# A change to a kernel

A Trainium2 kernel in raw Bass. Each change is traced through the code before it is run; then its result is given, and at the end why.

## The inputs

From the reference program:

~~~python
D_MODEL = 1024
BATCH = 1
SEQ = 256
DEPTH = 2
POOL_WINDOWS = (2, 4, 8, 16)
N_POOL_GROUPS = len(POOL_WINDOWS)
POOL_WIDTH = D_MODEL // 2
POOL_GROUP = POOL_WIDTH // N_POOL_GROUPS
RET_HEADS = 4
RET_QK_DIM = 64
RET_V_DIM = 128
RET_WIDTH = RET_HEADS * RET_V_DIM
RET_CHUNK = 128
ROPE_BASE = 10000.0
AB_SPLITS = (POOL_WIDTH,
             POOL_WIDTH + RET_HEADS * RET_QK_DIM,
             POOL_WIDTH + 2 * RET_HEADS * RET_QK_DIM,
             POOL_WIDTH + 2 * RET_HEADS * RET_QK_DIM + RET_WIDTH)
AB_IN = POOL_WIDTH + 2 * RET_HEADS * RET_QK_DIM + 2 * RET_WIDTH
AB_OUT_IN = POOL_WIDTH + RET_WIDTH
HGRN_HEADS = 8
HGRN_EXPAND = 128
HGRN_FDIM = HGRN_HEADS * HGRN_EXPAND
HGRN_V_DIM = D_MODEL // HGRN_HEADS
HGRN_CHUNK = 32
C_SPLITS = (HGRN_FDIM, 2 * HGRN_FDIM, 2 * HGRN_FDIM + D_MODEL)
C_IN = 2 * HGRN_FDIM + 2 * D_MODEL
PEER_HEADS = 8
PEER_NKEYS = 128
PEER_EXPERTS = PEER_NKEYS * PEER_NKEYS
PEER_KEY_DIM = 256
PEER_HALF = PEER_KEY_DIM // 2
def setup_inputs(seed=0):
    out = dict(first_inputs(seed))
    for name, value in second_inputs(seed + 1).items():
        if name != "x":
            out[name + "_2"] = value
    return out
def setup_inputs(seed=0):
    import zlib
    import numpy as np
    out = dict(_drawn_inputs(seed))
    spreads = {}
    factors = {'pool_scale': 3.306, 'ret_norm_g': 3.698, 'hgrn_norm_g': 4.118}
    for name, (base, spread) in spreads.items():
        noise = np.random.default_rng([zlib.crc32(name.encode()), seed]).standard_normal(out[name].shape)
        drawn = base * np.exp(spread * noise) if base else spread * noise
        out[name] = jnp.asarray(drawn.astype(out[name].dtype))
    for name, factor in factors.items():
        out[name] = (out[name] * factor).astype(out[name].dtype)
    return out
~~~

## The kernel

This version passes the check below. Parts that the changes do not touch are left out, as marked.

~~~python
from contextlib import ExitStack
import numpy as np
import concourse.bass as bass
from concourse import mybir
F32 = mybir.dt.float32
F32R = mybir.dt.float32r
BF16 = mybir.dt.bfloat16
FP16 = mybir.dt.float16
U32 = mybir.dt.uint32
ALU = mybir.AluOpType
ACT = mybir.ActivationFunctionType
AX = mybir.AxisListType.X
P = 128
D = 1024
DC = D // P
T = 256
NT = T // P
META = 16
TM = T + META
SLOTS = 3
# ... lines 21 to 23 left out
KEYS = 128
TOPK = 16
EARLY = KEYS // 2
# ... lines 27 to 29 left out
SELS = HEADS * TOPK
# ... lines 31 to 37 left out
VREST = KEYS - BATCHES
assert BATCHES == KEYS - EARLY and HEAD > SLOTS and HEAD % 2 == 0 and EXP_AT % UNROLL == 0 and VREST % SLOTS == 1
# ... lines 40 to 48 left out
RMS_EPS = 1e-6
STREAM = [("ab_in", 8, "col"), ("ab_wide", 8, "wide"), ("ab_out", 8, "row"),
          ("wq0", HP, "col"), ("u0", KEYS, "col"), ("v0", KEYS, "row"),
          ("c_in", 16, "col"), ("c_wide", 8, "wide"), ("c_gate", 8, "col"), ("c_out", 8, "row"),
          ("wq1", HP, "col"), ("u1", KEYS, "col"), ("v1", KEYS, "row"),
          ("s_in", 21, "col"), ("s_gate", 12, "wide"), ("s_conv", 12, "col"), ("s_out", 16, "row"),
# ... lines 55 to 61 stand in the diff
class Slab:
    def __init__(self, base, turn=None):
        self.base, self.turn = base, turn
    def __add__(self, n):
        return Slab(self.base + n, self.turn)
    def __sub__(self, n):
        return Slab(self.base - n, self.turn)
    @property
    def slot(self):
        return self.base % SLOTS
    def index(self, less=0):
        n = self.base - less
        return n if self.turn is None else self.turn * SLOTS + n
    def half(self):
        return self.base // 2 if self.turn is None else self.turn // 2 * SLOTS + self.base // 2
    def round(self, times=1, more=0):
        n = (self.base // SLOTS) * times + more
        return n if self.turn is None else self.turn * times + n
class Steps:
    def __init__(self, eng, sem):
        self.eng, self.sem, self.n = eng, sem, 0
    def do(self, ins):
        ins.then_inc(self.sem, 1)
        self.n += 1
    def join(self):
        self.eng.wait_ge(self.sem, self.n)
class Kernel:
    def __init__(self, nc, ctx, dram, out, stages):
        self.nc, self.d, self.out = nc, dram, out
        self.stages = stages
        self.first, self.kind, self.cols_before, self.rows_before = {}, [], [0], [0]
        self.count = {}
        for name, n, kind in STREAM:
            if STAGE_OF[name] not in stages:
# ... lines 96 to 108 left out
        def sem(name):
            self.sem_names.append(name)
            return ctx.enter_context(nc.semaphore(name))
# ... lines 112 to 114 left out
        self.x_hi = sb("x_hi", [P, DC, TM], F32R)
        self.x_lo = sb("x_lo", [P, DC, TM], F32R)
        self.h = sb("h_tok", [P, NT, D])
        self.big = sb("work", [P, KEYS * T])
# ... lines 119 to 122 left out
        self.pairs = sb("pairs_of_i1_i2", [P, 2, T, 2], FP16)
        self.i1, self.i2 = self.pairs[:, 0, :, :], self.pairs[:, 1, :, :]
        self.oh2_all = sb("gated_onehot_i2", [P, 2, PARTS, GB, EARLY], FP16)
        self.oh2 = self.oh2_all[:, :, :, :, :]
        self.mask2 = sb("mask_i2", [P, GB, EARLY], FP16)
# ... lines 128 to 131 left out
        self.ident = sb("ident", [P, P])
        self.iota_b = sb("iota_fp16", [P, P], FP16)
        self.small = sb("small", [P, 128])
# ... lines 135 to 137 left out
        self.load = [sem(f"slab_loaded{i}") for i in range(SLOTS)]
        self.hi = [sem(f"hi_ready{i}") for i in range(SLOTS)]
        self.lo = [sem(f"lo_ready{i}") for i in range(SLOTS)]
        self.used = sem("slab_used")
        self.evac = sem("column_evacuated")
# ... lines 143 to 148 stand in the diff
        self.h_part = sem("h_part_ready")
        self.tile_full = sem("tile_summed_in_psum")
        self.half_done = sem("half_of_slab_done")
        self.mean = sem("mean_ready")
        self.xt = sem("x_transposed")
        self.xhi = sem("x_hi_ready")
        self.x_ready = sem("x_ready")
# ... lines 156 to 162 left out
        self.meta = sem("meta_loaded")
# ... lines 164 to 187 left out
    def cols(self, s):
        n = self.cols_before[s.base]
        return n if s.turn is None else s.turn * SLOTS + n
    def after_s(self, name):
        return "s" in self.stages and self.stages.index("s") < self.stages.index(name)
    def rows_in_slot(self, s, more=0):
        n = sum(self.kind[m] == "row" for m in range(s.slot, s.base, SLOTS)) + more
        return n if s.turn is None else s.turn + n
    def rows(self, s, more=0):
        n = self.rows_before[s.base] + more
        return n if s.turn is None else s.turn * SLOTS + n
    def parts_before(self, stage):
        return 4 * self.stages.index(stage)
    def gates_before(self, layer, late):
        peers = sum(name[:4] == "peer" for name in self.stages[:self.stages.index(f"peer{layer}")])
# ... lines 203 to 212 left out
    def next(self, sem, n=1):
        self.skip(sem, n)
        self.eng.wait_ge(sem, self.seen[sem.name])
# ... lines 216 to 220 left out
NORMED = 6 * D
# ... lines 222 to 225 left out
KEYT = SCORES + NT * HP * KEYS
# ... lines 227 to 229 left out
assert KEYT + HP * KEYS <= KEYS * T
def view(t, at, *shape, p=P):
    n = int(np.prod(shape))
    v = t[0:p, at:at + n]
    if len(shape) == 1:
        return v
# ... lines 236 to 241 stand in the diff
    def __call__(self, *shape, p=P):
        v = view(self.k.big, self.at, *shape, p=p)
        self.at += int(np.prod(shape))
        assert self.at <= self.end, (self.at, self.end)
        return v
def slab_view(k, s):
    return (k.w_hi[s.slot][:, :].rearrange("p (c n) -> p c n", c=DC),
            k.w_lo[s.slot][:, :].rearrange("p (c n) -> p c n", c=DC))
def sync_program(k, sp):
    w = Waits(sp)
    def put(name, s, n):
        if s.turn is not None or s.base >= SLOTS:
            sp.wait_ge(k.lo[s.slot], s.round())
        src = k.d[name][:, n, :] if name[0] == "v" else k.d[name][n, :, :]
        sp.dma_start(k.ring[s.slot][:, :], src).then_inc(k.load[s.slot], 16)
    def stream(name, at=0, to=None):
        first = k.first[name]
        to = k.count[name] if to is None else to
        rounds = (to - at) // SLOTS
        if rounds > 1:
            with sp.Fori(0, rounds) as i:
                for p in range(SLOTS):
                    put(name, Slab(first + at + p, i), i * SLOTS + (at + p))
            at += rounds * SLOTS
        for n in range(at, to):
            put(name, Slab(first + n), n)
    def row(name, dst, i, sem):
        src = k.d[name][i:i + 1, :]
        sp.dma_start(dst, src.to_broadcast([P, src.shape[1]])).then_inc(sem, 16)
    def load(dst, name, i):
        sp.dma_start(dst, k.d[name]).then_inc(k.mload[i], 16)
    def params(stage, between=lambda: None):
        def one_row(src, dst, sem):
            row(*src[:1], dst, src[1], sem)
            between()
        def one(dst, name, i):
            load(dst, name, i)
            between()
        def norm(slot, gain, bias=None):
            one_row(gain, view(k.big, G_AT[slot], D), k.param[slot])
            if bias:
                one_row(bias, view(k.big, G_AT[slot] + D, D), k.param[slot])
        if stage == "ab":
            ab = MixAB(k)
            for dst, name in ((ab.cos, "cos"), (ab.sin, "sin"), (ab.count, "pool_count"), (ab.pool_w, "pool_w"),
                              (ab.pool_scale, "pool_scale"), (ab.decay, "ret_decay")):
                one(dst, name, 0)
            one_row(("ret_g", 0), ab.gain, k.mload[0])
            norm(0, ("ln_g", 0), ("ln_b", 0))
        elif stage == "peer0":
            norm(1, ("ln_g", 1), ("ln_b", 1))
        elif stage == "c":
            norm(2, ("ln_g", 2), ("ln_b", 2))
            c = MixC(k)
            one(c.bound, "hgrn_lb", 1)
            one(c.restart, "restart", 1)
            one(c.causal.bitcast(F32), "chunk_causal", 1)
            one(c.gain, "hgrn_g", 1)
        elif stage == "peer1":
            norm(1, ("ln_g", 3), ("ln_b", 3))
        elif stage == "s":
            s = MixS(k)
            sp.dma_start(s.meta, k.d["meta"]).then_inc(k.meta, 16)
            between()
            norm(2, ("g_mix", 0))
            norm(0, ("g_ffn", 0))
            for dst, name in s.loads():
                one(dst, name, 2)
            for dst, name in s.rows():
                one_row((name, 0), dst, k.mload[2])
        else:
            norm(1, ("g_final", 0))
    def peer(n):
        layer = int(k.stages[n][4])
        wq, at = f"wq{layer}", SLOTS + 1
        stream(wq, SLOTS if n == 0 else 0, at)
        if n:
            sp.wait_ge(k.h_part, k.parts_before(f"peer{layer}"))
        keys = view(k.big, KEYT, HP, KEYS)
        for quad in range(4):
            cut = slice(quad * 4, quad * 4 + 4)
            sp.dma_start(keys[:, cut, :], k.d["keys"][layer][:, cut, :]).then_inc(k.keys, 16)
            stream(wq, at, at + 3)
            at += 3
        stream(f"u{layer}")
        values, at = f"v{layer}", EARLY + 6
        stream(values, 0, at)
        read = Slab(k.first[values] + EARLY)
        sp.wait_ge(k.coef[read.slot], k.rows_in_slot(read, 1))
        def two_slabs():
            nonlocal at
            stream(values, at, at + 2)
            at += 2
# ... lines 335 to 347 stand in the diff
        calls += 1
# ... lines 349 to 356 stand in the diff
        else:
            for part in PARTS_OF[stage]:
                stream(f"{stage}_{part}", opened if n == 0 and part == "in" else 0)
    for t in range(NT):
        src = view(k.big, NORMED + t * D, D) if k.stages[-1] in ("s", "peer2") else k.h[:, t, :]
        for half in range(2):
            cut = slice(half * 512, (half + 1) * 512)
            sp.wait_ge(k.h_part, 4 * len(k.stages) - 3 + 2 * t + half)
            sp.dma_start(k.out[t * P:(t + 1) * P, cut], src[:, cut]).then_inc(k.stored, 16)
    sp.wait_ge(k.stored, 32 * NT)
def split_rest(k, eng, s):
    eng.wait_ge(k.hi[s.slot], s.round(1, 1))
    eng.tensor_tensor(k.w_lo[s.slot][:, :], k.ring[s.slot][:, :], k.w_hi[s.slot][:, :].bitcast(F32),
                      ALU.subtract).then_inc(k.lo[s.slot], 1)
def gpsimd_program(k, pool):
    def run(name, at, rounds):
        with pool.Fori(0, rounds) as i:
            for p in range(SLOTS):
                split_rest(k, pool, Slab(k.first[name] + at + p, i))
    def some(name, at, to):
        for n in range(at, to):
            split_rest(k, pool, Slab(k.first[name] + n))
# ... lines 379 to 381 left out
    def peer(layer):
        stage(f"wq{layer}", HP)
# ... lines 384 to 386 left out
    for name in k.stages:
        if name[:4] == "peer":
            peer(int(name[4]))
# ... lines 390 to 398 left out
class Tensor:
# ... lines 400 to 412 left out
    def features(self, s, n=T, fresh=False, at=0, bank=None):
        k = self.k
        bank = k.col[s.slot] if bank is None else bank
# ... lines 416 to 418 left out
        for c in range(DC):
            if fresh and c % 4 == 0:
                self.w.next(k.x_ready, 2)
            ins = self.split_matmuls(bank[:, 0:n], (hi[:, c, :], lo[:, c, :]),
                                     (k.x_hi[:, c, at:at + n], k.x_lo[:, c, at:at + n]), c == 0, c == DC - 1)
        ins.then_inc(k.used, 1)
    def wide(self, s, c, banks, at=0):
        k = self.k
        self.slab_ready(s)
        for t in range(NT):
            cut = slice(at + t * P, at + (t + 1) * P)
            for half in range(2):
                n = slice(half * 512, (half + 1) * 512)
                ins = self.split_matmuls(banks[t * 2 + half][:, :], (k.x_hi[:, c, cut], k.x_lo[:, c, cut]),
                                         (k.w_hi[s.slot][:, n], k.w_lo[s.slot][:, n]), c == 0, c == DC - 1)
        ins.then_inc(k.used, 1)
    def rows(self, s, y_hi, y_lo, start, stop):
        k = self.k
        self.slab_ready(s)
        for t in range(NT):
            for half in range(2):
                cut, n = slice(t * P, (t + 1) * P), slice(half * 512, (half + 1) * 512)
                ins = self.split_matmuls(k.acc[t * 2 + half][:, :], (y_hi[:, cut], y_lo[:, cut]),
                                         (k.w_hi[s.slot][:, n], k.w_lo[s.slot][:, n]), start, stop,
                                         skip_group_check=True)
# ... lines 444 to 453 stand in the diff
            for c in range(DC):
                ins = pe.transpose(k.misc[:, c * META:(c + 1) * META], meta[:, c * P:(c + 1) * P],
# ... lines 456 to 470 stand in the diff
        q = view(k.big, QT, HP, T)
        keys = view(k.big, KEYT, HP, KEYS)
        def scores(quad):
            w.next(k.keys, 16)
            pe.wait_ge(k.evac, k.cols_before[first + 4 * quad + 4])
            for t in range(NT):
                if quad >= 2:
                    w.next(k.s_evac)
                for j in range(4):
                    hp = quad * 4 + j
                    ins = pe.matmul(k.acc[(2 * quad + t) % 4][:, j * KEYS:(j + 1) * KEYS], q[:, hp, t * P:(t + 1) * P],
# ... lines 482 to 499 left out
        for t in range(NT):
            pe.transpose(k.misc[:, t * P:(t + 1) * P], r.i1[t], k.ident[:, :])
            pe.transpose(k.acc[0][:, t * P:(t + 1) * P], r.gate[t], k.ident[:, :])
            ins = pe.transpose(k.acc[0][:, T + t * P:T + (t + 1) * P], r.i2[t], k.ident[:, :])
# ... lines 504 to 506 left out
        def gates(b, late, wait=True):
# ... lines 508 to 551 left out
        self.row_slab(Slab(values), start=True)
# ... lines 553 to 559 left out
        self.row_tail(first + KEYS)
# ... lines 561 to 564 left out
    def row_tail(self, end):
# ... lines 566 to 568 left out
        def part(n, t, half):
            slot = n % SLOTS
            cut, cols = slice(t * P, (t + 1) * P), slice(half * 512, (half + 1) * 512)
# ... lines 572 to 580 left out
        for half in range(2):
            part(last - 1, 1, half).then_inc(*((k.used, 1) if half else (k.half_done, 1)))
            part(last, 1, half).then_inc(*((k.used, 1) if half else (k.tile_full, 1)))
    def row_stage(self, name, count, at=0, to=None):
        for n in range(at, count - SLOTS if to is None else to):
            self.row_slab(Slab(self.k.first[name] + n), n == 0)
        if to is None:
# ... lines 588 to 602 stand in the diff
            e.peer(int(name[4]))
        else:
            MIXERS[name](k).tensor(e)
class Scalar:
    AHEAD = SLOTS
    def __init__(self, k, act):
        self.k, self.act, self.w = k, act, Waits(act)
        self.own = Steps(act, k.act_step)
    def split_lead(self, s):
        k, act = self.k, self.act
        if s.turn is None and s.base >= k.total:
            return
        if s.turn is not None or s.base >= SLOTS:
            act.wait_ge(k.used, s.index(SLOTS - 1))
        act.wait_ge(k.load[s.slot], s.round(16, 16))
        act.activation(k.w_hi[s.slot][:, :], k.ring[s.slot][:, :], ACT.Copy).then_inc(k.hi[s.slot], 1)
    def column(self, s, dst, func=ACT.Copy, n=T, src=None):
        k, act = self.k, self.act
        act.wait_ge(k.used, s.index(-1))
        src = k.col[s.slot][:, 0:n] if src is None else src(k.col[s.slot])
        act.activation(dst, src, func).then_inc(k.evac, 1)
        self.split_lead(s + self.AHEAD)
    def leads(self, first, count):
        for n in range(count):
            self.split_lead(Slab(first + n + self.AHEAD))
    def wide(self, last, parts, sem):
        k, act = self.k, self.act
# ... lines 630 to 635 stand in the diff
        self.act.activation(k.x_hi[:, :, 0:META], k.misc[:, 0:DC * META].rearrange("p (c t) -> p c t", c=DC),
                            ACT.Copy).then_inc(k.xhi, 1)
    def lead_x(self, tiles, at=0):
        k, act, w = self.k, self.act, self.w
        for t in tiles:
            for half in range(2):
                w.next(k.xt)
                act.activation(k.x_hi[:, 4 * half:4 * half + 4, at + t * P:at + (t + 1) * P],
                               k.acc[t * 2 + half][:, :].rearrange("p (c t) -> p c t", c=4), ACT.Copy)\
                   .then_inc(k.xhi, 1)
    def std(self, src, dst, bias=0.0):
        k, act = self.k, self.act
        self.w.next(k.var)
        act.activation(dst, src, ACT.Sqrt, bias=bias).then_inc(k.std, 1)
    def centred_squares(self, t):
        k = self.k
        self.w.next(k.mean)
        for half in range(2):
            self.square(k.acc[t * 2 + half][:, :], 2 * t + half, bias=k.small[:, 20 + t:21 + t])
    def tile_std(self, t, bias=0.0):
        self.std(self.k.small[:, 4 + t:5 + t], self.k.small[:, 8 + t:9 + t], bias)
    def square(self, src, n, bias=0.0):
        k, act, rows, cols = self.k, self.act, src.shape[0], src.shape[1]
        if self.w.count(k.sq):
            act.wait_ge(k.sq, self.w.count(k.sq))
        act.activation(view(k.big, JUNK, cols, p=rows), src, ACT.Square, bias=bias, accum_out=k.small[0:rows, 40 + n:41 + n])\
# ... lines 662 to 665 left out
        for half in range(2):
# ... lines 667 to 669 left out
    def finish(self, name, end):
        k, act = self.k, self.act
        after = k.stages[k.stages.index(name) + 1:][:1]
        act.activation(k.small[:, 46:47], k.small[:, 47:48], ACT.Sqrt)
        if after == ("s",):
            self.w.next(k.meta, 16)
            self.square(MixS(k).meta, 2 * NT)
            self.tile_std(NT)
        self.split_lead(Slab(end))
        if name in RMS_AFTER:
            for t in range(NT):
                self.tile_squares(t)
            if after:
                self.lead_x([0])
                self.split_lead(Slab(end + 1))
                self.lead_x([1])
                self.split_lead(Slab(end + 2))
            return
        eps = k.small[:, 49:50]
        if after != ("s",):
# ... lines 690 to 693 left out
            self.split_lead(Slab(end + 1))
            self.lead_x([0])
            self.lead_x([1])
            self.split_lead(Slab(end + 2))
        else:
            for t in range(NT):
# ... lines 700 to 702 left out
                self.split_lead(Slab(end + 1 + t))
# ... lines 704 to 707 left out
            self.lead_x(range(NT), at=META)
    def peer(self, layer):
        k, act, w = self.k, self.act, self.w
        first = k.first[f"wq{layer}"]
        q = view(k.big, QT, HP, T)
        scores = view(k.big, SCORES, NT, HP * KEYS)
        def evacuate(quad):
            for t in range(NT):
                w.next(k.s_full)
                act.activation(scores[:, t, quad * 512:(quad + 1) * 512], k.acc[(2 * quad + t) % 4][:, :], ACT.Copy)\
# ... lines 718 to 723 left out
        act_of = view(k.big, 0, KEYS, T)
# ... lines 725 to 740 left out
        act.activation(k.neg_i1[:, :], k.misc[:, 0:T], ACT.Copy, scale=-1.0).then_inc(k.i1_ready, 1)
# ... lines 742 to 744 left out
        with act.Fori(0, (KEYS - EARLY - HEAD) // UNROLL - 1) as i:
            for p in range(UNROLL):
                expert(i * UNROLL + (EARLY + HEAD + p), Slab(first + EARLY + HEAD + p, i * 2))
        for n in range(KEYS - UNROLL, KEYS - 1):
            expert(n, Slab(first + n))
        values = k.first[f"v{layer}"]
        def coef_lead(s):
            act.wait_ge(k.used, s.index(SLOTS - 1))
            act.activation(k.c_hi[s.slot][:, :], act_of[:, s.index(values), :], ACT.Copy).then_inc(k.coef_h, 1)
# ... lines 754 to 756 left out
        expert(KEYS - 1, Slab(first + KEYS - 1))
# ... lines 758 to 767 left out
        def late(n, i=None):
            s = Slab(values + n + self.AHEAD, i)
            self.split_lead(s)
# ... lines 771 to 785 left out
        at = values + BATCHES + 2
        self.split_lead(Slab(at))
        coef_lead(Slab(at))
        with act.Fori(0, (VREST - SLOTS) // SLOTS) as i:
            for p in range(1, SLOTS + 1):
                self.split_lead(Slab(at + p, i))
                coef_lead(Slab(at + p, i))
        for n in range(KEYS - (VREST - SLOTS) % SLOTS, KEYS):
            self.split_lead(Slab(values + n))
# ... lines 795 to 797 left out
        lay = Lay(k, ROUTE)
# ... lines 799 to 805 left out
        self.half = lay(HEADS, TOPK).bitcast(U32)
        self.half_b = lay(SELS).bitcast(BF16).rearrange("p (n two) -> p n two", two=2)
        self.sums = [lay(HEADS) for _ in range(NT)]
class Vector:
    def __init__(self, k, dve):
        self.k, self.dve, self.w = k, dve, Waits(dve)
        self.own = Steps(dve, k.dve_step)
    def rest_meta(self):
        k = self.k
# ... lines 815 to 821 stand in the diff
            for t in range(NT):
                dve.wait_ge(k.xhi, before + (3 if half == 0 and t else 2 * t + half + 1))
# ... lines 824 to 831 stand in the diff
        if half == 0:
            self.w.next(k.tile_full)
        elif t:
            dve.wait_ge(k.used, last + 1)
        acc, h = k.acc[t * 2 + half][:, :], k.h[:, t, half * 512:(half + 1) * 512]
        ins = dve.scalar_tensor_tensor(h if saved else acc, h, alpha, acc, ALU.mult, ALU.add,
                                       accum_out=k.small[:, 16 + 2 * t + half:17 + 2 * t + half] if sums else None)
# ... lines 839 to 842 left out
    def inverse_std(self, t):
        k, dve = self.k, self.dve
        self.w.next(k.std)
        self.own.do(dve.reciprocal(k.small[:, 12 + t:13 + t], k.small[:, 8 + t:9 + t]))
        self.own.join()
    def layer_norm(self, slot, last, rms_next):
        k, dve, own = self.k, self.dve, self.own
        gain, bias = view(k.big, G_AT[slot], D), view(k.big, G_AT[slot] + D, D)
# ... lines 851 to 853 left out
        def minus_mean(t):
            own.join()
            dve.tensor_scalar(k.small[:, 20 + t:21 + t], k.small[:, 16 + 2 * t:17 + 2 * t],
                              k.small[:, 17 + 2 * t:18 + 2 * t], -1.0 / D, ALU.add, ALU.mult).then_inc(k.mean, 1)
            self.w.skip(k.mean, 1)
        def centre(t, half):
# ... lines 860 to 862 left out
            own.do(dve.scalar_tensor_tensor(acc, acc, k.small[:, 20 + t:21 + t], gain[:, half * 512:(half + 1) * 512],
                                            ALU.add, ALU.mult))
        def variance(t):
            dve.tensor_scalar(k.small[:, 4 + t:5 + t], k.small[:, 40 + 2 * t:41 + 2 * t],
                              k.small[:, 41 + 2 * t:42 + 2 * t], 1.0 / D, ALU.add, ALU.mult).then_inc(k.var, 1)
        def scale(t, half):
            cut, acc = slice(half * 512, (half + 1) * 512), k.acc[t * 2 + half][:, :]
            dve.scalar_tensor_tensor(k.h[:, t, cut], acc, k.small[:, 12 + t:13 + t], bias[:, cut], ALU.mult, ALU.add)\
               .then_inc(k.rms_in if rms_next else k.h_part, 1)
# ... lines 872 to 897 left out
        else:
            scale(1, 1)
            self.w.skip(k.h_part, 4)
# ... lines 901 to 910 left out
    def mean_square(self, t):
        k, dve, own = self.k, self.dve, self.own
        sums = k.small[:, 40 + 2 * t:41 + 2 * t]
        if t < NT:
            self.w.next(k.sq, 2)
            own.do(dve.tensor_tensor(sums, sums, k.small[:, 41 + 2 * t:42 + 2 * t], ALU.add))
# ... lines 917 to 919 left out
        dve.tensor_scalar(k.small[:, 4 + t:5 + t], sums, 1.0 / D, RMS_EPS, ALU.mult, ALU.add).then_inc(k.var, 1)
    def rms_norm(self, t, slot):
# ... lines 922 to 925 left out
        for half in range(2):
            cut = slice(half * 512, (half + 1) * 512)
            self.w.next(k.rms_in)
            dve.scalar_tensor_tensor(view(k.big, NORMED + t * D + half * 512, 512), k.h[:, t, cut],
                                     k.small[:, 12 + t:13 + t], view(k.big, G_AT[slot], D)[:, cut],
                                     ALU.mult, ALU.mult).then_inc(k.h_part, 1)
    def norm_meta(self):
# ... lines 933 to 936 left out
        self.dve.scalar_tensor_tensor(view(k.big, NORMED + NT * D, D, p=META), MixS(k).meta,
                                      k.small[0:META, 12 + NT:13 + NT], view(k.big, G_AT[2], D)[0:META, :],
                                      ALU.mult, ALU.mult).then_inc(k.meta_ready, 1)
    def coef_early(self, src, s):
        k, dve = self.k, self.dve
        dve.tensor_copy(k.c_hi[s.slot][:, :], src).then_inc(k.coef_h, 1)
        self.coef_rest(src, s)
    def coef(self, src, s):
        k, dve = self.k, self.dve
        dve.wait_ge(k.used, s.index(SLOTS - 1))
        dve.tensor_copy(k.c_hi[s.slot][:, :], src).then_inc(k.coef_h, 1)
        dve.wait_ge(k.coef_h, k.rows(s, 1))
        dve.tensor_tensor(k.c_lo[s.slot][:, :], src, k.c_hi[s.slot][:, :].bitcast(F32),
                          ALU.subtract).then_inc(k.coef[s.slot], 1)
    def coef_rest(self, src, s):
        k, dve = self.k, self.dve
        dve.wait_ge(k.coef_h, k.rows(s, 1))
        dve.tensor_tensor(k.c_lo[s.slot][:, :], src, k.c_hi[s.slot][:, :].bitcast(F32),
                          ALU.subtract).then_inc(k.coef[s.slot], 1)
    def top16(self, rows, top, index):
        dve, own = self.dve, self.own
# ... lines 958 to 972 left out
    def route(self, t):
        k, dve, own = self.k, self.dve, self.own
        r = Route(k)
        scores = view(k.big, SCORES, NT, HP, KEYS)
        cand = view(k.big, CAND, HEADS, TOPK * TOPK)
# ... lines 978 to 989 left out
        dve.tensor_tensor(best, best, r.sums[t].unsqueeze(2).to_broadcast([P, HEADS, TOPK]), ALU.subtract)\
           .then_inc(k.m_ready, 1)
        pick = view(k.big, PICK, SELS * TOPK // 2).bitcast(BF16).rearrange("p (n a) -> p n a", a=TOPK)
        heads = pick.rearrange("p (h k) a -> p h k a", k=TOPK)
        pairs = [P, SELS, TOPK // 2, 2]
        for half, dst in enumerate((r.i1[t], r.i2[t])):
# ... lines 996 to 1002 left out
            own.do(dve.tensor_tensor(pick.rearrange("p n (a two) -> p n a two", two=2),
                                     r.half_b.unsqueeze(2).to_broadcast(pairs),
                                     k.iota_b[:, 0:TOPK].rearrange("p (a two) -> p a two", two=2).unsqueeze(1)
                                     .to_broadcast(pairs), ALU.is_equal))
# ... lines 1007 to 1011 left out
    def peer(self, layer):
        k, dve, w, own = self.k, self.dve, self.w, self.own
# ... lines 1014 to 1033 left out
        for n in range(PARTS):
            own.do(dve.tensor_copy(k.gate[:, :, n, :, :], left.unsqueeze(3).to_broadcast([P, BATCHES, GB, 2])))
            own.join()
            if n + 1 < PARTS:
                own.do(dve.tensor_tensor(left, left, k.gate[:, :, n, :, 0], ALU.subtract))
                own.join()
        experts = view(k.big, 0, KEYS, T)
        def onehots(b, late, wait=True):
            _, at, g0 = k.gate_pass(layer, late)
            if b.turn is not None or b.base + g0 > 1:
                dve.wait_ge(k.g_full, b.index() + (g0 - 1))
            slot, tokens = b.base % 2, bass.ds(b.index() * GB, GB)
            pairs = k.iota_b[:, :].rearrange("p (i two) -> p i two", two=2)
            shape = [P, GB, EARLY // 2, 2]
            mask = k.mask2[:, :, :].rearrange("p t (i two) -> p t i two", two=2)
            if wait:
                dve.wait_ge(k.oh_ready, b.index() + g0)
            dve.tensor_tensor(mask, pairs[:, at // 2:(at + EARLY) // 2, :].unsqueeze(1).to_broadcast(shape),
                              k.i2[:, tokens, :].unsqueeze(2).to_broadcast(shape), ALU.is_equal)\
               .then_inc(k.mask_ready, 1)
            if slot == 0 or not late:
                shape = [P, GB, P // 2, 2]
                dve.tensor_tensor(k.oh1[:, slot, :, :].rearrange("p t (i two) -> p t i two", two=2),
                                  pairs.unsqueeze(1).to_broadcast(shape),
# ... lines 1058 to 1084 left out
        def early(n, i=None):
# ... lines 1086 to 1092 left out
            for s in (n + 2, n + 3):
                if i is not None or s >= SLOTS:
                    split_rest(k, dve, Slab(late_u + s, i))
# ... lines 1096 to 1099 left out
        split_rest(k, dve, Slab(first + 2))
        self.coef_rest(experts[:, 2, :], Slab(first + 2))
        dve.wait_ge(k.evac, k.cols_before[first])
        def value(s):
            split_rest(k, dve, s)
            if s.turn is not None or s.base < first + BATCHES:
# ... lines 1106 to 1120 left out
        def rest(s):
            split_rest(k, dve, s)
            self.coef_rest(experts[:, s.index(first), :], s)
        at = first + BATCHES + 2
        rest(Slab(at))
        with dve.Fori(0, (VREST - SLOTS) // SLOTS) as i:
            for p in range(1, SLOTS + 1):
                rest(Slab(at + p, i))
        for n in range(KEYS - (VREST - SLOTS) % SLOTS, KEYS):
            rest(Slab(first + n))
def vector_program(k, dve):
    e = Vector(k, dve)
# ... lines 1133 to 1149 stand in the diff
            before_s = name == "peer1"
            if before_s:
                e.norm_meta()
            e.layer_norm({"ab": 0, "c": 2}.get(name, 1), last, before_s)
# ... lines 1154 to 1163 stand in the diff
            end = k.first[f"v{name[4]}"] + KEYS
        else:
            MIXERS[name](k).scalar(e)
            end = k.first[f"{name}_out"] + k.count[f"{name}_out"]
            e.leads(k.first[f"{name}_out"] + MIXERS[name].OUT_AHEAD,
                    k.count[f"{name}_out"] - MIXERS[name].OUT_AHEAD - SLOTS)
        e.finish(name, end)
class MixAB:
# ... lines 1172 to 1175 left out
    def __init__(self, k):
# ... lines 1177 to 1179 left out
        lay = Lay(k, MIX)
# ... lines 1181 to 1192 left out
        self.v = lay(NT, RH * P)
        self.g = lay(NT, RH * P)
        self.probs = lay(RH, 3 * P)
        self.o = lay(NT, RH * P)
        self.stats = lay(NT, RH, 6)
# ... lines 1198 to 1209 stand in the diff
            for c in chunks:
                e.wide(Slab(first + 8 + c), c, banks)
        wide(0, 1, 2, 3, 4)
        w.next(k.mload[0], 16 * self.CONSTS)
        w.next(m["pool_ready"])
# ... lines 1215 to 1221 left out
        for h in range(RH):
            rows = slice(h * self.HALF, (h + 1) * self.HALF)
            for src, to, out in ((0, slice(0, T), slice(0, T)), (1, slice(P, T), slice(T, T + P))):
                for half in range(2):
                    r = self.rot[half]
                    ins = pe.matmul(k.acc[h][:, out], r[rows, 1, src * P:(src + 1) * P], r[rows, 0, to],
# ... lines 1228 to 1233 left out
        for h in range(RH):
            cut = slice(h * P, (h + 1) * P)
# ... lines 1236 to 1241 left out
        def transposes(pair):
            w.next(m["ret_y"])
            for j in range(2 * pair, 2 * pair + 2):
                for t in range(NT):
                    ins = pe.transpose(self.yT[pair][:, j % 2 * T + t * P:j % 2 * T + (t + 1) * P],
                                       self.o[:, t, j * P:(j + 1) * P], k.ident[:, :])
# ... lines 1248 to 1252 left out
    def scalar(self, e):
# ... lines 1254 to 1259 left out
        e.leads(first + 8, DC)
        e.wide(first + 8 + DC - 1, [(k.col[0], self.v[:, 0, :], ACT.Copy), (k.col[2], self.v[:, 1, :], ACT.Copy),
# ... lines 1262 to 1265 left out
        act.activation(k.small[:, 46:47], k.small[:, 47:48], ACT.Sqrt)
        e.std(self.var, self.std)
        e.leads(out + 1, 2)
        for pair in range(2):
            w.next(k.m["ret_yT"])
            act.activation(self.y[:, 4 + 2 * pair:6 + 2 * pair, :],
                           self.yT[pair][:, :].rearrange("p (c t) -> p c t", c=2), ACT.Copy)\
# ... lines 1273 to 1275 left out
    def vector(self, e):
        k, dve, w, own = self.k, e.dve, e.w, e.own
# ... lines 1278 to 1282 left out
        def split(*chunks):
            for c in chunks:
                split_rest(k, dve, Slab(first + 8 + c))
        dve.wait_ge(k.evac, first + POOLG)
        end = self.PAD + T
        for j in range(POOLG):
            for g in range(j, POOLG):
                at = self.PAD - (2 ** (g + 1) - 2 ** (j + 1))
                src = self.u if j == 0 else self.win[(j - 1) % 2]
                own.do(dve.tensor_tensor(self.win[j % 2][:, g, at:end], src[:, g, at:end],
                                         src[:, g, at - 2 ** j:end - 2 ** j], ALU.add))
# ... lines 1294 to 1299 left out
        dve.tensor_tensor(self.pooled, self.pooled, self.u[:, :, self.PAD:], ALU.subtract)\
# ... lines 1301 to 1303 left out
        for n, (half, table) in enumerate(((0, self.cos), (1, self.sin), (1, self.cos), (0, self.sin))):
# ... lines 1305 to 1307 left out
        own.do(dve.tensor_tensor(self.rot[0], self.prod[0], self.prod[1], ALU.subtract))
# ... lines 1309 to 1341 left out
        for pair in range(2):
            for t in range(NT):
                for h in range(2 * pair, 2 * pair + 2):
                    n = t * RH + h
                    own.do(dve.tensor_scalar(self.o[:, t, h * P:(h + 1) * P], self.out[t][:, h * P:(h + 1) * P],
                                             self.mean_var[:, n, 0:1], self.inv[:, n:n + 1], ALU.subtract, ALU.mult))
            own.join()
            cut = slice(2 * pair * P, 2 * (pair + 1) * P)
# ... lines 1350 to 1354 left out
class MixC:
# ... lines 1356 to 1361 left out
        lay = Lay(k, MIX)
# ... lines 1363 to 1399 left out
    def tensor(self, e):
# ... lines 1401 to 1405 left out
        for c in range(DC):
# ... lines 1407 to 1415 left out
        for t in range(NT):
            for h in range(CH):
                cut = slice(t * P, (t + 1) * P)
# ... lines 1419 to 1425 left out
        for t in range(NT):
            for h in range(CH):
                ins = pe.transpose(self.block(k.acc, t, h), self.b[:, h, t * P:(t + 1) * P], k.ident[:, :])
# ... lines 1429 to 1435 left out
        def outers(group):
# ... lines 1437 to 1440 left out
            for h in range(half * 4, half * 4 + 4):
                for n, bank in zip(self.chunks(t), self.outer_banks(t), strict=True):
                    rows = slice(n % self.PER_TILE * CCH, (n % self.PER_TILE + 1) * CCH)
# ... lines 1444 to 1446 left out
        def cross(group):
            t, half = self.GROUPS[group]
            pe.wait_ge(m["c_state"], self.states_before(group) + len(self.chunks(t)))
            for h in range(half * 4, half * 4 + 4):
                for n in range(max(1, t * self.PER_TILE), (t + 1) * self.PER_TILE):
                    rows = slice(n % self.PER_TILE * CCH, (n % self.PER_TILE + 1) * CCH)
# ... lines 1453 to 1494 left out
        def exp(dst, half, ready, scale=1.0):
# ... lines 1496 to 1542 left out
        k, dve, w, own = self.k, e.dve, e.w, e.own
        m = k.m
        before = k.cols_before[k.first["c_in"]]
# ... lines 1546 to 1605 left out
        for group, (t, half) in enumerate(self.GROUPS):
# ... lines 1607 to 1631 left out
class MixS:
# ... lines 1633 to 1658 left out
        lay = Lay(k, MIX)
        self.meta = lay(D, p=META)
# ... lines 1661 to 1663 left out
        self.after = lay(P)
# ... lines 1665 to 1690 left out
        self.ones = k.oh1.rearrange("p j t i -> p (j t i)").bitcast(F32)[:, 0:P]
# ... lines 1692 to 1707 left out
        before = k.cols_before[first]
# ... lines 1709 to 1858 left out
    def scalar(self, e):
# ... lines 1860 to 1862 left out
        before = k.cols_before[first]
# ... lines 1864 to 1878 left out
        def gate(q):
            for t, bank in enumerate(self.gate_banks(first)):
# ... lines 1881 to 1884 left out
                act.activation(self.z[:, t, q * 512:(q + 1) * 512], bank[:, :], ACT.Copy).then_inc(m["s_zc"], 1)
# ... lines 1886 to 1892 left out
        for n in range(self.SLABS):
# ... lines 1894 to 1902 left out
            if n == 8:
                w.next(m["s_diff"])
                act.activation(self.sums, self.sums, ACT.Exp).then_inc(m["s_exp2"], 1)
                for b, t in enumerate((0, self.M)):
                    w.next(m["s_btokT"])
                    _, rows = self.tile(t)
                    act.activation(self.btok[0:rows, b, :], self.pair[b][0:rows, :], ACT.Copy).then_inc(m["s_btok"], 1)
# ... lines 1910 to 1933 left out
        def evacuate(b):
            w.next(m["s_yT"])
            for c in range(2):
                i = 2 * b + c
                ins = act.activation(self.yT[:, i, :], self.banks[b % 4][:, c * T:(c + 1) * T], ACT.Copy,
# ... lines 1939 to 1951 left out
    def vector(self, e):
        k, dve, w, own = self.k, e.dve, e.w, e.own
# ... lines 1954 to 1956 left out
        before = k.cols_before[first]
        w.next(k.mload[2], 16 * self.LOADS)
        own.do(dve.memset(self.ones, 1.0))
# ... lines 1960 to 1977 left out
        def x_tokens(i):
            w.next(m["s_xsT"])
            cut, psum = slice(i * P, (i + 1) * P), self.seg[i % 2]
# ... lines 1981 to 2083 left out
        for n in range(self.SLABS + 2):
# ... lines 2085 to 2094 left out
            if n == 4:
# ... lines 2096 to 2100 left out
                own.do(dve.tensor_scalar(self.t[0], self.t[2], 1.0, None, ALU.subtract))
# ... lines 2102 to 2120 left out
            if n == 7:
# ... lines 2122 to 2127 left out
                dve.tensor_tensor(self.sums[:, 2, :, :], self.sums[:, 1, :, :], self.sums[:, 0, :, :], ALU.subtract)\
# ... lines 2129 to 2178 left out
MIXERS = {"ab": MixAB, "c": MixC, "s": MixS}
def build(nc, dram, out, stages):
    with ExitStack() as ctx:
        k = Kernel(nc, ctx, dram, out, stages)
        block = ctx.enter_context(nc.Block())
        @block.sync
        def _(sp):
            sync_program(k, sp)
# ... lines 2187 to 2196 left out
        def _(dve):
            vector_program(k, dve)
def columns(w):
    n = w.shape[1] // P
    return np.ascontiguousarray(w.reshape(DC, P, n, P).transpose(2, 1, 0, 3)).reshape(n, P, D)
# ... lines 2202 to 2207 stand in the diff
    d["ab_in"] = columns(w[:, np.concatenate([np.arange(512), *half])])
    d["ab_wide"] = w[:, 1024:2048].reshape(DC, P, D)
    d["ab_out"] = a["ab_w_out"][0].reshape(8, P, D)
    w = a["c_w_in"][0]
    d["c_in"] = columns(w[:, np.concatenate([np.arange(D, 2 * D), np.arange(D)])])
    d["c_wide"] = w[:, 2 * D:3 * D].reshape(DC, P, D)
    d["c_gate"] = columns(w[:, 3 * D:4 * D])
    d["c_out"] = a["c_w_out"][0].reshape(8, P, D)
    for n, (wq, sub, u, v) in enumerate(((a["peer_w_q"][0], None, a["peer_u"][0], a["peer_v"][0]),
                                         (a["peer_w_q"][1], None, a["peer_u"][1], a["peer_v"][1]),
                                         (a["w_q_2"][0], None, a["expert_u_2"][0], a["expert_v_2"][0]))):
        d[f"wq{n}"] = columns(wq)
        d[f"u{n}"] = np.ascontiguousarray(u.reshape(KEYS, KEYS, DC, P).transpose(1, 3, 2, 0)).reshape(KEYS, P, D)
        d[f"v{n}"] = v.reshape(KEYS, KEYS, D)
    keys = np.concatenate([a["peer_sub_keys"], a["sub_keys_2"]])
    d["keys"] = np.ascontiguousarray(keys.reshape(3, HP, KEYS, P).transpose(0, 3, 1, 2))
    d["ln_g"] = a["ln_g"].reshape(4, D)
    d["ln_b"] = a["ln_b"].reshape(4, D)
    d["g_mix"], d["g_ffn"], d["g_final"] = a["g_mix_2"], a["g_ffn_2"], a["g_final_2"][None]
    d["pool_w"] = np.ascontiguousarray(a["pool_w"][0].transpose(1, 0, 2))
    d["pool_scale"] = np.ascontiguousarray(a["pool_scale"][0].reshape(POOLG, P).T)
    d["ret_g"] = a["ret_norm_g"]
    d["ident"] = np.eye(P, dtype=np.float32)
# ... lines 2231 to 2241 left out
    d["ret_decay"] = np.ascontiguousarray(np.concatenate([decay, decay[:, :, :P]], 2).transpose(1, 0, 2))\
        .astype(np.float32)
    d["hgrn_lb"] = np.ascontiguousarray(a["hgrn_lb"].reshape(2, CH, P).transpose(2, 0, 1))
    d["hgrn_g"] = np.ascontiguousarray(a["hgrn_norm_g"][0].reshape(CH, P).T)
# ... lines 2246 to 2253 left out
    conv = w[:, at_sc:].reshape(D, 3, MixS.SC, P)[:, [1, 2, 0]]
    d["s_conv"] = columns(np.ascontiguousarray(conv.transpose(0, 2, 1, 3)).reshape(D, 3 * MixS.SC * P))
    z = w[:, at_z:at_x].reshape(DC // 2, 2, P, 3, 512).transpose(3, 0, 2, 1, 4)
    d["s_gate"] = np.ascontiguousarray(z).reshape(12, P, D)
    d["s_out"] = np.concatenate([a["w_out_2"][0][SW:], a["w_out_2"][0][:SW]]).reshape(16, P, D)
    d["meta"] = a["meta_tokens_2"]
    order = np.concatenate([np.arange(MixS.XS, MixS.CONVS), np.arange(MixS.XS)])
    d["conv_w"] = np.ascontiguousarray(a["conv_ssd_w_2"][0].reshape(4, MixS.CONVS, P)[:, order].transpose(2, 1, 0))
    d["conv_b"] = np.ascontiguousarray(a["conv_ssd_b_2"][0].reshape(MixS.CONVS, P)[order].T)
    d["sc_w"] = np.ascontiguousarray(a["conv_sc_w_2"][0].reshape(3, 4, P).transpose(2, 1, 0))
    d["dt_bias"], d["a_log"], d["d_skip"] = a["dt_bias_2"], a["a_log_2"], a["d_skip_2"]
    d["ssd_norm"] = np.ascontiguousarray(a["ssd_norm_w_2"][0].reshape(MixS.XS, P).T)
# ... lines 2266 to 2268 left out
def kernel(**inputs):
# ... lines 2270 to 2274 left out
    arrays = {f"in_{name}": _np.ascontiguousarray(v) for name, v in arrange(inputs).items()}
# ... lines 2276 to 2280 left out
    return r.results[0]["out_h"].reshape(1, T, D)
~~~

## The check

Each version is built for the chip and then run in the instruction-level simulator with its race detector on. The run must end, and the outputs must be finite and agree with the reference within bounds. A version can fail by a data race, a semaphore race, a deadlock, NaN or inf, wrong values, a read of memory that it has not written, or a refusal by the build. The simulator fills memory that was never written with NaN and refuses most reads of bytes that still belong to an earlier tile.

## Change 1, to the kernel above

~~~diff
--- before.py
+++ after.py
@@ -55,7 +55,7 @@
           ("wq2", HP, "col"), ("u2", KEYS, "col"), ("v2", KEYS, "row")]
 PARTS_OF = {"ab": ("in", "wide", "out"), "c": ("in", "wide", "gate", "out"), "s": ("in", "gate", "conv", "out")}
 RMS_AFTER = ("s", "peer2")
-BUSY = {"ab": (0, 0, 12), "peer0": (0, 0, 0), "c": (0, 0, 0), "peer1": (0, 0, 0), "s": (0, 0, 0), "peer2": (0, 0, 0)}
+WARM_UP = 30
 STAGES = ("ab", "peer0", "c", "peer1", "s", "peer2")
 STAGE_OF = {f"{x}_{part}": x for x in ("ab", "c", "s") for part in ("in", "wide", "gate", "conv", "out")} | {
     f"{x}{n}": f"peer{n}" for x in ("wq", "u", "v") for n in range(3)}
@@ -143,6 +143,7 @@
         self.const = sem("ident_loaded")
         self.iota = sem("iota_loaded")
         self.xload = sem("x_loaded")
+        self.xTload = [sem(f"x_transposed_loaded{i}") for i in range(2)]
         self.param = [sem(f"norm_param{i}_loaded") for i in range(3)]
         self.dve_step = sem("dve_step")
         self.act_step = sem("act_step")
@@ -236,6 +237,8 @@
     names = "abcd"[:len(shape)]
     sizes = dict(zip(names[1:], shape[1:], strict=True))
     return v.rearrange(f"p ({' '.join(names)}) -> p {' '.join(names)}", **sizes)
+def first_x(k):
+    return view(k.big, KEYS * T - DC * T, DC, T)
 class Lay:
     def __init__(self, k, at, end=KEYS * T):
         self.k, self.at, self.end = k, at, end
@@ -335,13 +338,15 @@
         for stage in k.stages[n:n + 2]:
             params(stage, two_slabs)
         stream(values, at)
+    head = f"{k.stages[0]}_in"
+    put(head, Slab(0), 0)
+    for half in range(2):
+        cut = slice(half * DC // 2, (half + 1) * DC // 2)
+        sp.dma_start(first_x(k)[:, cut, :], k.d["xT"][:, cut, :]).then_inc(k.xTload[half], 16)
+    for n in range(1, SLOTS):
+        put(head, Slab(n), n)
     sp.dma_start(k.ident[:, :], k.d["ident"]).then_inc(k.const, 16)
-    for t in range(NT):
-        sp.dma_start(k.h[:, t, :], k.d["x"][t * P:(t + 1) * P, :]).then_inc(k.xload, 16)
     sp.dma_start(view(k.big, JUNK, P), k.d["iota"]).then_inc(k.iota, 16)
-    head = "wq" + k.stages[0][4] if k.stages[0][:4] == "peer" else f"{k.stages[0]}_in"
-    for n in range(SLOTS):
-        put(head, Slab(n), n)
     opened, calls = SLOTS, 0
     def slab_between():
         nonlocal opened, calls
@@ -349,8 +354,9 @@
         if calls >= 3 and opened < k.count[head]:
             put(head, Slab(opened), opened)
             opened += 1
-    if k.stages[0][:4] != "peer":
-        params(k.stages[0], slab_between)
+    params(k.stages[0], slab_between)
+    for t in range(NT):
+        sp.dma_start(k.h[:, t, :], k.d["x"][t * P:(t + 1) * P, :]).then_inc(k.xload, 16)
     for n, stage in enumerate(k.stages):
         if stage[:4] == "peer":
             peer(n)
@@ -444,10 +450,10 @@
         ins.then_inc(k.used, 1)
     def keep_busy(self, n):
         k = self.k
-        ones = k.ident[:, :].bitcast(BF16)
+        ones = k.small[:, :].bitcast(BF16)
         for _ in range(n):
             self.pe.matmul(k.col[2][:, 0:2 * P], ones[:, 0:P], ones, start=True, stop=True)
-    def transpose_x(self, src, meta, parts, busy):
+    def transpose_x(self, src, meta, parts):
         k, pe = self.k, self.pe
         if meta is not None:
             self.w.next(k.meta_ready)
@@ -456,15 +462,12 @@
                                    k.ident[0:META, 0:META])
             ins.then_inc(k.xt, 1)
         for t in range(NT):
-            self.keep_busy(busy[t])
             for half in range(2):
-                if parts:
-                    pe.wait_ge(k.h_part, parts - 4 + 2 * t + half + 1)
+                pe.wait_ge(k.h_part, parts - 4 + 2 * t + half + 1)
                 for c in range(4):
                     ins = pe.transpose(k.acc[t * 2 + half][:, c * P:(c + 1) * P],
                                        src[t][:, (4 * half + c) * P:(4 * half + c + 1) * P], k.ident[:, :])
                 ins.then_inc(k.xt, 1)
-        self.keep_busy(busy[NT])
     def peer(self, layer):
         k, pe, w = self.k, self.pe, self.w
         first = k.first[f"wq{layer}"]
@@ -588,15 +591,16 @@
             self.row_tail(self.k.first[name] + count)
 def tensor_program(k, pe):
     e = Tensor(k, pe)
-    pe.wait_ge(k.const, 16)
-    pe.wait_ge(k.xload, 16 * NT)
-    for name in k.stages:
+    pe.wait_ge(k.dve_step, 1)
+    e.keep_busy(WARM_UP)
+    MIXERS[k.stages[0]](k).tensor(e)
+    for name in k.stages[1:]:
         if name == "s" or k.after_s(name):
             src = [view(k.big, NORMED + t * D, D) for t in range(NT)]
         else:
             src = [k.h[:, t, :] for t in range(NT)]
         meta = view(k.big, NORMED + 2 * D, D, p=META) if name == "s" else None
-        e.transpose_x(src, meta, k.parts_before(name), BUSY[name])
+        e.transpose_x(src, meta, k.parts_before(name))
         if name == "s":
             e.w.next(k.x_ready)
         if name[:4] == "peer":
@@ -630,6 +634,12 @@
         act.wait_ge(k.used, last + 1)
         for bank, dst, func in parts:
             act.activation(dst, bank[:, :], func).then_inc(sem, 1)
+    def lead_first_x(self, pairs):
+        k, act = self.k, self.act
+        for n in pairs:
+            cut = slice(2 * n, 2 * n + 2)
+            act.wait_ge(k.xTload[n // 2], 16)
+            act.activation(k.x_hi[:, cut, 0:T], first_x(k)[:, cut, :], ACT.Copy).then_inc(k.xhi, 1)
     def lead_meta(self):
         k = self.k
         self.w.next(k.xt)
@@ -815,7 +825,15 @@
         self.w.next(k.xhi)
         self.dve.tensor_tensor(k.x_lo[:, :, 0:META], k.misc[:, 0:DC * META].rearrange("p (c t) -> p c t", c=DC),
                                k.x_hi[:, :, 0:META].bitcast(F32), ALU.subtract).then_inc(k.x_ready, 1)
-    def rest_x(self, at=0, lead=None):
+    def rest_first_x(self):
+        k, dve = self.k, self.dve
+        split_rest(k, dve, Slab(0))
+        for n in range(4):
+            cut = slice(2 * n, 2 * n + 2)
+            self.w.next(k.xhi)
+            dve.tensor_tensor(k.x_lo[:, cut, 0:T], first_x(k)[:, cut, :], k.x_hi[:, cut, 0:T].bitcast(F32),
+                              ALU.subtract).then_inc(k.x_ready, 1)
+    def rest_x(self, at=0):
         k, dve, w = self.k, self.dve, self.w
         before = w.count(k.xhi)
         for half in range(2):
@@ -824,8 +842,6 @@
                 cut = (slice(None), slice(4 * half, 4 * half + 4), slice(at + t * P, at + (t + 1) * P))
                 dve.tensor_tensor(k.x_lo[cut], k.acc[t * 2 + half][:, :].rearrange("p (c t) -> p c t", c=4),
                                   k.x_hi[cut].bitcast(F32), ALU.subtract).then_inc(k.x_ready, 1)
-                if lead is not None and half == t == 0:
-                    split_rest(k, dve, lead)
         w.skip(k.xhi, 4)
     def add_residual(self, t, half, last, alpha, sums=False, saved=False):
         k, dve, own = self.k, self.dve, self.own
@@ -1133,17 +1149,20 @@
     e.own.do(dve.memset(k.small[:, :], 1.0))
     e.own.join()
     e.own.do(dve.memset(k.small[:, 49:50], LN_EPS))
+    e.rest_first_x()
     dve.wait_ge(k.iota, 16)
     e.own.do(dve.tensor_copy(k.iota_b[:, :], view(k.big, JUNK, P)))
-    dve.wait_ge(k.xload, 16 * NT)
     for name in k.stages:
-        e.rest_x(META if name == "s" else 0, lead=Slab(0) if name == k.stages[0] else None)
+        if name != k.stages[0]:
+            e.rest_x(META if name == "s" else 0)
         if name[:4] == "peer":
             e.peer(int(name[4]))
             last = k.first[f"v{name[4]}"] + KEYS - 1
         else:
             MIXERS[name](k).vector(e)
             last = k.first[f"{name}_out"] + k.count[f"{name}_out"] - 1
+        if name == k.stages[0]:
+            dve.wait_ge(k.xload, 16 * NT)
         if name in RMS_AFTER:
             e.finish_rms(name, last)
         else:
@@ -1154,10 +1173,12 @@
 def scalar_program(k, act):
     e = Scalar(k, act)
     act.wait_ge(k.dve_step, 1)
-    for t in range(NT):
-        e.lead_x([t])
-        e.split_lead(Slab(t))
-    e.split_lead(Slab(NT))
+    act.activation(k.small[:, 46:47], k.small[:, 47:48], ACT.Copy)
+    e.split_lead(Slab(0))
+    e.lead_first_x(range(2))
+    e.split_lead(Slab(1))
+    e.lead_first_x(range(2, 4))
+    e.split_lead(Slab(2))
     for name in k.stages:
         if name[:4] == "peer":
             e.peer(int(name[4]))
@@ -1198,12 +1219,14 @@
         self.mean_var = lay(NT * RH, 2)
         self.var, self.std, self.inv = lay(NT * RH), lay(NT * RH), lay(NT * RH)
         self.y = lay(8, T)
+        assert lay.at <= KEYS * T - DC * T
     def tensor(self, e):
         k, pe, w = self.k, e.pe, e.w
         m = k.m
         first = k.first["ab_in"]
         for n in range(8):
             e.features(Slab(first + n), fresh=n == 0)
+        pe.wait_ge(k.const, 16)
         pe.wait_ge(k.evac, k.cols_before[first + 8])
         banks = [*k.col, k.misc]
         def wide(*chunks):
@@ -2202,6 +2225,7 @@
 def arrange(inputs):
     a = {name: np.asarray(v) for name, v in inputs.items()}
     d = {"x": a["x"][0]}
+    d["xT"] = np.ascontiguousarray(a["x"][0].T.reshape(DC, P, T).transpose(1, 0, 2))
     w = a["ab_w_in"][0]
     half = [np.concatenate([np.arange(at + h * 64 + lo, at + h * 64 + lo + 32) for h in range(RH)])
             for lo in (0, 32) for at in (512, 768)]
~~~

### Trace

1. Inventory, in diff order.
- `BUSY` becomes `WARM_UP = 30`.
- Two semaphores `xTload[0..1]` are added.
- `first_x` names the last DC*T elements of `big`.
- The SP program loads slab 0, the `xT` halves, slabs 1 and 2, `ident`, `iota`, the stage parameters, then `x` into `k.h`.
- `keep_busy` reads `k.small` instead of `k.ident`; `transpose_x` loses `busy` and the condition on its wait.
- `tensor_program` waits for `dve_step` 1, runs 30 warm-up matmuls, then goes straight into the first mixer.
- `lead_first_x` (ScalarE) and `rest_first_x` (VectorE) fill `x_hi` and `x_lo`; `rest_x` loses `lead`.
- VectorE's `xload` wait moves behind the first mixer.
- ScalarE gains a Copy into `small[:, 46:47]`.
- `MixAB` gains an assertion and a `const` wait. `arrange` gains `xT`.

2. `first_x`: `big` holds KEYS*T = 32768 fp32 per partition, and DC*T = 2048, so the view covers 30720..32767. The host array is `x.T.reshape(8, 128, 256).transpose(1, 0, 2)`, shape [128, 8, 256]. Partition p, chunk c, token t is x[t, c*128+p], which is what the old transposes put in `x_hi[:, c, t]`. Each DMA copies [128, 4, 256] to the same shape. `slice(half * DC // 2, ...)` gives 0:4 and 4:8. The layout is right.

3. Can anything land on 30720..32767 during the read? The mixer's layout ends below it by `assert lay.at <= KEYS * T - DC * T`. The iota staging at `JUNK` and the gains at `G_AT` have their constants left out, so nothing is concluded from them.

4. Counts of `xhi` and `x_ready`. `lead_first_x(range(2))` waits for `xTload[0]` and gives `xhi` 1, 2; `range(2, 4)` waits for `xTload[1]` and gives 3, 4. `rest_first_x` takes `w.next(k.xhi)` at 1, 2, 3, 4 and raises `x_ready` to 4. `features` with `fresh` waits for 2 before c = 0 and 4 before c = 4. Value 2 covers chunks 0..3, value 4 covers 4..7. Later `rest_x` reads `before = w.count(k.xhi)` = 4, the same start as when the old path made four increments.

5. `xt`: the old first stage made four increments on TensorE and four `next` calls on ScalarE. Both are gone together, so later counts agree. For stages from index 1, `parts - 4 + 2t + half + 1` starts at 1 for `peer0`, matching the h_part increments of `ab`.

6. Is there a start-up cycle? ScalarE splits slab 0 after `load[0]` reaches 16, which needs only SP's first DMA. VectorE's `split_rest(Slab(0))` waits for `hi[0]` 1, from that split. ScalarE reaches slabs 1 and 2 after waits on `xTload`, both issued before any SP wait. SP's first possible wait is in `slab_between`, on `lo[0]` 1, and VectorE supplies it before its `iota` wait. No cycle appears in the printed lines; GpSimd's share of slabs 1 and 2 is in left-out lines.

7. Removed waits. `const` used to be waited on at the top of the TensorE program. Warm-up no longer reads `ident`, the eight feature slabs do not either, and `pe.wait_ge(k.const, 16)` stands before the rest of the mixer. `xload` guarded `k.h`; the residual add reads `h` after `dve.wait_ge(k.xload, 16 * NT)`, placed before the finish calls. Both are covered.

8. Warm-up operands. `k.small` is [128, 128] fp32, so the bitcast is [128, 256] bf16. The stationary operand is `ones[:, 0:P]`, fp32 columns 0..63; the moving operand is all 256 bf16, fp32 columns 0..127. The output is 256 fp32 = 1024 bytes of `col[2]`, within one bank. It is read by nobody until slab 2's features restart the group on the same engine. Sizes and memories are legal, and the first memset has written all the bytes.

9. Is `small` still while TensorE reads it? TensorE waits only on `pe.wait_ge(k.dve_step, 1)`. VectorE runs `e.own.do(dve.memset(k.small[:, :], 1.0))` (step 1), then `e.own.join()`, which waits for that same 1, then `e.own.do(dve.memset(k.small[:, 49:50], LN_EPS))` (step 2). So matmul 0 and the second memset are released by the same value. Column 49 is bf16 elements 98 and 99, inside both operands of every warm-up matmul. Nothing makes TensorE wait for 2, and nothing makes VectorE wait for TensorE.

10. A second writer is released by that increment. ScalarE does `act.wait_ge(k.dve_step, 1)` and at once `act.activation(k.small[:, 46:47], k.small[:, 47:48], ACT.Copy)`. Column 46 is bf16 elements 92 and 93, again in both operands. The Copy carries no semaphore and waits on nothing from TensorE. The Trainium skill's overview says engines run independently and synchronise only through semaphores, and calls unsynchronised access to the same memory a hazard.

11. Could timing hide it? Trip 0, trip 15 and trip 29 all read the whole of `small`. By the skill's tensor engine page, a cold matmul with N = 256 takes about 213 ns, so thirty span about 6 µs. Both one-column writes fall due at the start of that span. Copying 1.0 over 1.0 leaves column 46's value unchanged, and `col[2]` is discarded, so results would stay right; the accesses are unordered all the same.

12. Do the two column writes clash with each other? ScalarE touches 46 and 47, VectorE 49; these are disjoint. The clash is with TensorE only.

13. Weighing: data layout, counts and moved waits hold where printed. The certain fault is at kernel start: TensorE reads all of `k.small` with no order against VectorE's write of column 49 or ScalarE's write of column 46. It should be met before any output exists, and it harms no value. The forecast is a data race on `small`, reported by the race detector during warm-up.

Verdict before the run: it fails with a data race (chance of passing: 9 in 100).

### Result

The version failed with a data race.

~~~text
RaceCondition: Single-core race (core 0)
READ(small) without proper synchronization with prior op WRITE(small) which is DVE instruction #2, but this READ is only synchronized with DVE instructions through #1.
Prior Instruction I-14504 : DVE Memset wait:S[dve_step]>=1 out=[dt.float32@small_set+49:[[128, 128], [1, 1]]] mode=Const constant=925353388  update:S[dve_step]++1
Current Instruction I-4832 :  PE Matmult wait:S[dve_step]>=1 out=[dt.float32@col2_set:[[512, 128], [1, 256]]] in=[dt.bfloat16@small_set:[[256, 128], [1, 256]], dt.bfloat16@small_set:[[256, 128], [1, 128]]] start_tensor_calc=True stop_tensor_calc=True tile_size=(128, 128) tile_position=(0, 0) 
~~~

## Trying a fix

Steps 9 and 10 found this fault. DVE instruction #2, the Memset at `small_set+49`, and the PE Matmult both wait only for `dve_step` 1, and the matmul reads every column. A repair must also part the matmul from ScalarE's column 46; reading columns 64 to 127 avoids both writes.

~~~diff
--- before.py
+++ after.py
@@ -56,5 +56,5 @@
 PARTS_OF = {"ab": ("in", "wide", "out"), "c": ("in", "wide", "gate", "out"), "s": ("in", "gate", "conv", "out")}
 RMS_AFTER = ("s", "peer2")
-WARM_UP = 30
+WARM_UP = 60
 STAGES = ("ab", "peer0", "c", "peer1", "s", "peer2")
 STAGE_OF = {f"{x}_{part}": x for x in ("ab", "c", "s") for part in ("in", "wide", "gate", "conv", "out")} | {
@@ -451,7 +451,7 @@
     def keep_busy(self, n):
         k = self.k
-        ones = k.small[:, :].bitcast(BF16)
+        ones = k.small[:, :].bitcast(BF16)[:, P:2 * P]
         for _ in range(n):
-            self.pe.matmul(k.col[2][:, 0:2 * P], ones[:, 0:P], ones, start=True, stop=True)
+            self.pe.matmul(k.col[2][:, 0:P], ones, ones, start=True, stop=True)
     def transpose_x(self, src, meta, parts):
         k, pe = self.k, self.pe
~~~

Both operands now cover fp32 columns 64 to 127, written only by the first memset, which `dve_step` 1 counts. Columns 46 and 49 lie outside, and 60 matmuls of 128 columns keep the streamed total of 30 times 256. No semaphore count moves. The remaining risk is a hidden clash at `JUNK` or `G_AT`, whose constants are left out, chiefly because the iota copy now follows `rest_first_x`. A pass is more likely than not. Chance of passing: 80 in 100.

The patched version passed the check.

The pass confirms that no checked race remains between the warm-up and the writes of columns 46 and 49; the patched version was not run on a chip. The patch cures the fault by parting the bytes and adds no wait. The risk at `JUNK` and `G_AT` was a guess at left-out lines, and no clash showed. The two hunks were run only together.

## Why change 1 failed

The message shows the rule at work: a read comes after another engine's write only where the reading engine's waits cover that write, directly or through a third engine; here they reach only DVE instruction #1. A write that is not counted must itself be made to wait for the read, and neither holds here. Before the change `keep_busy` read `k.ident`, which TensorE took up after `pe.wait_ge(k.const, 16)`, and the printed lines write `ident` by its DMA alone. Later writes to `small` therefore did not concern the warm-up.

On a chip the fault is likely harmless (not run). Column 49 holds either 1.0 or `LN_EPS`, the products go to `col[2]`, and the first matmul of slab 2's features has `c == 0` as its start flag. The Trainium skill's PSUM page says such a matmul overwrites. No kept value depends on the warm-up's read of the raced bytes, although the skill's overview calls unsynchronised access to the same memory a hazard.

The trace in hindsight. The forecast was right, and step 9 decided it with the exact pair: `matmul 0 and the second memset are released by the same value`.

Step 11 is false in `thirty span about 6 µs`. That keeps the cold 213 ns for all thirty (6.4 µs). The skill has the clock doubling after about 4 µs, give or take 0.5, and a warm gap near 109 ns, so the span is about 5 to 5.5 µs. The conclusion does not depend on it.

Step 10's second writer, the ScalarE Copy into column 46, is real by the code but not in the message. The patched version lacks that race, because its warm-up reads only columns 64 to 127 of `small`.

Steps 3 and 6 left `JUNK`, `G_AT` and GpSimd's share of slabs 1 and 2 open on left-out lines. The patched version keeps these, so its pass clears them in the simulator only.

To carry over. When an engine's start-up wait is set to a counter value, list every write to the buffer it reads, including later one-column writes and those of other engines released by the same value. For a buffer in SBUF, each must touch other bytes or be ordered before or after the read; harmless values do not stop the race detector.
